# A change to a kernel

A Trainium2 kernel in Tile. Each change is traced through the code before it is run; then its result is given, and at the end why.

## The inputs

From the reference program:

~~~python
D_MODEL = 1024
BATCH = 1
SEQ = 256
DEPTH = 2
D_MIX = D_MODEL
D_CONV = D_MIX // 4
D_LRU = D_MIX // 4
D_ATTN = D_MIX // 2
CONV_KERNEL = 31
LRU_HEADS = 4
LRU_HEAD_DIM = D_LRU // LRU_HEADS
LRU_CONV = 4
LRU_C = 8.0
HEAD_DIM = 64
N_Q_HEADS = D_ATTN // HEAD_DIM
N_KV_HEADS = 2
GQA_REP = N_Q_HEADS // N_KV_HEADS
KV_DIM = N_KV_HEADS * HEAD_DIM
WINDOW = 128
BLOCK = 128
REL_BUCKETS = 32
REL_MAX_DIST = 128
D_FF = 2816
ALPHA = (2.0 * DEPTH) ** 0.25
BETA = (8.0 * DEPTH) ** -0.25
LN_EPS = 1e-5
D_IN = 2 * D_CONV + 2 * D_LRU + D_ATTN + 2 * KV_DIM
DEPTH_2 = 1
GRID_W = 64
CTX_LEN = 256
ATT_HEADS = 8
ATT_KV_HEADS = 2
ATT_GROUPS = ATT_HEADS // ATT_KV_HEADS
ATT_DIM = ATT_HEADS * HEAD_DIM
KV_DIM_2 = ATT_KV_HEADS * HEAD_DIM
ROPE_BASE = 10000.0
ATT_SCALE = HEAD_DIM ** -0.5
NEG_INF = -1e30
RWKV_HEADS = 8
RWKV_DIM = RWKV_HEADS * HEAD_DIM
DECAY_LORA = 64
ICL_LORA = 64
GATE_LORA = 128
GN_EPS = 64e-5
N_EXPERTS = 32
TOP_K = 4
D_EXPERT = D_MODEL
SWIGLU_LIMIT = 7.0
def setup_inputs(seed=0):
    out = dict(first_inputs(seed))
    for name, value in second_inputs(seed + 1).items():
        if name != "x":
            out[name + "_2"] = value
    return out
def setup_inputs(seed=0):
    import zlib
    import numpy as np
    out = dict(_drawn_inputs(seed))
    spreads = {}
    factors = {'conv_dw_b': 3.121,
     'conv_ln_b': 4.797,
     'lru_ba': 6.479,
     'lru_bx': 8.0,
     'attn_sinks': 8.0,
     'g_post_ffn_2': 4.015,
     'att_sinks_2': 8.0,
     'w2_f_2': 3.088,
     'ln_x_b_2': 3.653,
     'b_router_2': 2.857,
     'b_gate_up_2': 8.0,
     'b_down_2': 8.0}
    for name, (base, spread) in spreads.items():
        noise = np.random.default_rng([zlib.crc32(name.encode()), seed]).standard_normal(out[name].shape)
        drawn = base * np.exp(spread * noise) if base else spread * noise
        out[name] = jnp.asarray(drawn.astype(out[name].dtype))
    for name, factor in factors.items():
        out[name] = (out[name] * factor).astype(out[name].dtype)
    return out
~~~

## The kernel

This version passes the check below. Parts that the changes do not touch are left out, as marked.

~~~python
import math
from contextlib import ExitStack
import numpy as np
import concourse.bass as bass
import concourse.tile as tile
from concourse import mybir
from concourse._compat import with_exitstack
F32 = mybir.dt.float32
F32R = mybir.dt.float32r
I32 = mybir.dt.int32
AF = mybir.ActivationFunctionType
ALU = mybir.AluOpType
AX = mybir.AxisListType
PSUM = bass.MemoryType.PSUM
P = 128
D = 1024
DEPTH = 2
DFF = 2816
NB = DFF // 256
ALPHA = (2.0 * DEPTH) ** 0.25
LN_EPS = 1e-5
RMS_EPS = 1e-6
GN_EPS = 64e-5
CK = 31
NEG = -1e30
# ... lines 26 to 31 stand in the diff
C_GPRE, C_N = 103, 111
class Ctx:
    pass
def bc(ap, n, axis):
    s = list(ap.shape)
    idx = [slice(None)] * len(s)
    idx.insert(axis, None)
# ... lines 39 to 45 stand in the diff
    def dump(name, ap):
        if name in dbg:
            nc.sync.dma_start(dbg[name], ap)
    consts = ctx.enter_context(tc.tile_pool(name="consts", bufs=1))
    def const(name, shape, dt=F32, src=None):
        t = consts.tile(shape, dt, name=name)
        if src is not None:
            nc.sync.dma_start(t, src)
        return t
    ident = const("ident", [P, P], src=a["ident"])
    def mm3(o, lh, ll, rh, rl, start, stop):
        T.matmul(o, lh, rh, start=start, stop=False)
        T.matmul(o, lh, rl, start=False, stop=False)
        T.matmul(o, ll, rh, start=False, stop=stop)
    def rstd_of(pool, ssum, scale, eps, tag, n=1):
        v = pool.tile([P, n], F32, name=tag + "v", tag=tag + "v")
        G.tensor_scalar(v, ssum, scale, eps, op0=ALU.mult, op1=ALU.add)
# ... lines 63 to 68 left out
    mods = const("mods", [P, 3, 512])
# ... lines 70 to 73 left out
    xf = [const(f"xf{t}", [P, D]) for t in range(2)]
    class Stream:
# ... lines 76 to 79 left out
        def ensure(self, i):
            while self.n < min(i + 1, len(self.srcs)):
                src = self.srcs[self.n]
                w = src.shape[-1]
# ... lines 84 to 116 left out
    def normed_T(pool, pst, xt, mod, dst_h, dst_l):
        xs = []
# ... lines 119 to 142 left out
    def proj_tok(ps, w, t, hh, hl_, n=256, off=0):
# ... lines 144 to 157 left out
    def wkv(pool, psb, pst, k2, f, s_in, s_out, yT):
# ... lines 159 to 171 left out
        S.activation(rn, rn, AF.Exp, scale=-0.5)
        kkn = pool.tile([P, 4, 256], F32, name="kkn")
        V.tensor_tensor(kkn, kkr, rn, op=ALU.mult)
        AR, BKT, M, kd = [], [], [], []
        PC = pool.tile([P, 2, 4, 4], F32, name="PC")
        for d in range(2):
# ... lines 178 to 229 left out
            for p in range(4):
                for h in range(2):
                    hs = slice(64 * h, 64 * h + 64)
# ... lines 233 to 241 left out
        X = pool.tile([P, 32, 32], F32, name="X", tag="e0")
# ... lines 243 to 314 left out
        for k in range(4):
# ... lines 316 to 341 left out
            for d in range(2):
                for p in range(4):
                    for h in range(2):
                        hs = slice(64 * h, 64 * h + 64)
                        T.matmul(ps[hs, d, p], BK[d][:, cs[d], p, hs], UV[d][:, cs[d], P * p + 64 * h:P * p + 64 * h + 64],
                                 start=True, stop=True)
            if k < 3 or s_out is not None:
                sn = s_out if k == 3 else sts[k % 2]
                for h in range(2):
                    hs = slice(64 * h, 64 * h + 64)
                    src = ps[hs]
                    if st is not None:
                        src = pool.tile([P, 2, 4, 64], F32, name="sa", tag="e0")[hs]
                        V.tensor_tensor(src, ps[hs], st[hs, :, :, h], op=ALU.add)
                    for d in range(2):
                        V.tensor_tensor(sn[hs, d, :, h], src[:, d], bc(PC[hs, d, :, cs[d]], 64, 2), op=ALU.mult)
            if yT is not None:
                py = psb.tile([P, 2, 4, 64], F32, name="wb", tag="wb")
                for d in range(2):
                    for p in range(4):
                        T.matmul(py[:, d, p], st[:, d, p].rearrange("q h i -> q (h i)"), AR[d][:, 4 * p + cs[d], 1],
                                 start=d == p == 0, stop=False, skip_group_check=True)
                        for h in range(2):
                            hs = slice(64 * h, 64 * h + 64)
                            m = 8 * p + 4 * h + cs[d]
                            T.matmul(py[hs, d, p], UV[d][:, cs[d], P * p + 64 * h:P * p + 64 * h + 64], Mv[d][:, m, 1],
                                     start=False, stop=d == 1 and p == 3, skip_group_check=True)
                for d in range(2):
                    dst = yT[:, :, 64 * cs[d]:64 * cs[d] + 64]
                    if k < 2:
                        S.copy(dst, py[:, d])
                    else:
                        V.tensor_tensor(dst, py[:, d], dst, op=ALU.add)
            if k < 3 or s_out is not None:
                st = sn
    def make_rows(mp, ps_pool, tag, rows, which):
        onesel = mp.tile([P, 4, P], F32, name="onesel")
        nc.scalar.dma_start(onesel, a["onesel"])
        for i, o in zip(which, rows):
            j = (3, 4, 2, 5)[i]
            if i:
                gr = mp.tile([P, D], F32, name="grow", tag="grow")
                nc.scalar.dma_start(gr, a["grow"][i - 1:i].to_broadcast([P, D]))
            for hf in range(2):
                r, g = divmod(2 * j + hf, 4)
                s_ = slice(512 * hf, 512 * hf + 512)
                ps = ps_pool.tile([P, 512], F32, name=tag, tag=tag)
                T.matmul(ps, onesel[:, g], mods[:, r], start=True, stop=True)
                if i == 0:
                    V.tensor_copy(o[:, s_], ps)
                elif i == 1:
# ... lines 393 to 399 stand in the diff
        k2 = second_consts(pool)
        with ExitStack() as pm:
            mp = pm.enter_context(tc.tile_pool(name="p0m", bufs=1))
            cT = mp.tile([P, 8, 32], F32, name="cT")
            nc.scalar.dma_start(cT, a["cT"])
            cth = mp.tile([P, 8, 32], F32, name="cth")
            S.activation(cth, cT, AF.Tanh, scale=0.5)
# ... lines 407 to 410 left out
            with ExitStack() as pw:
                wp = pw.enter_context(tc.tile_pool(name="p0w", bufs=4))
                for r in range(3):
                    ps = psb.tile([P, 512], F32, name="wb", tag="wb")
                    for k in range(8):
                        w = wp.tile([P, 2048], F32, name="wada", tag="wada")
# ... lines 417 to 420 left out
                    V.tensor_tensor(mods[:, r], ps, bada[:, r], op=ALU.add)
            pc = pst.tile([P, 512], F32, name="tp", tag="tp")
            for j in range(2):
                for c in range(8):
                    blk = 2 * j + c // 4
                    r, g = divmod(blk, 4)
                    T.matmul(pc[:, 2 * (8 * j + c):2 * (8 * j + c) + 2], mods[:, r, P * (c % 4):P * (c % 4) + P],
                             ident[:, 32 * g:32 * g + 2], start=True, stop=True)
# ... lines 429 to 434 left out
        f = Ctx()
# ... lines 436 to 439 left out
        with ExitStack() as pw:
            hp = pw.enter_context(tc.tile_pool(name="p0h", bufs=1))
            stg = pw.enter_context(tc.tile_pool(name="p0s", bufs=2))
            hlp = pw.enter_context(tc.tile_pool(name="p0l", bufs=2))
            brow = hp.tile([P, 768], F32, name="brow")
            nc.scalar.dma_start(brow, a["brow"].to_broadcast([P, 768]))
# ... lines 446 to 448 left out
            for t in range(2):
                x_ = hp.tile([P, D], F32, name=f"ctx{t}")
                nc.scalar.dma_start(x_, a["ctx"][t * P:(t + 1) * P])
                xt.append(x_)
# ... lines 453 to 460 left out
            for t in range(2):
# ... lines 462 to 464 left out
                V.tensor_tensor(kv, ps[:, :256], brow[:, 512:768], op=ALU.add)
                V.tensor_copy(vall[:, 2 + t], kv[:, P:256])
                ps = pst.tile([P, 512], F32, name="tp", tag="tp")
                T.transpose(ps[:, :P], kv[:, :P], ident)
                V.tensor_copy(kctx[:, t * P:(t + 1) * P], ps[:, :P])
        dump("ckT", f.kT)
        with ExitStack() as pw:
# ... lines 472 to 477 stand in the diff
            nc.sync.dma_start(out[0, t * P:(t + 1) * P], xf[t])
        return
    def block1():
        KF, KM = 0.25 / ALPHA, 1.0 / ALPHA
        EPS = LN_EPS / (ALPHA * ALPHA)
        with ExitStack() as p1:
            per = p1.enter_context(tc.tile_pool(name="p1", bufs=1))
            stg = p1.enter_context(tc.tile_pool(name="p1s", bufs=2))
            hlp = p1.enter_context(tc.tile_pool(name="p1l", bufs=5))
            pac = p1.enter_context(tc.tile_pool(name="p1a", bufs=2, space=PSUM))
            pgu = p1.enter_context(tc.tile_pool(name="p1g", bufs=2, space=PSUM))
            pst = p1.enter_context(tc.tile_pool(name="p1t", bufs=2, space=PSUM))
# ... lines 490 to 501 left out
            def ln_rows(j):
                if j >= 3 * DEPTH or j in lnr:
                    return
                g = per.tile([P, D], F32, name="lng", tag="lng", bufs=1)
                nc.scalar.dma_start(g, a["lng"][j:j + 1].to_broadcast([P, D]))
                b = per.tile([P, D], F32, name="lnb", tag="lnb", bufs=1)
                nc.scalar.dma_start(b, a["lnb"][j:j + 1].to_broadcast([P, D]))
                lnr[j] = (g, b)
            state = [Ctx(), Ctx()]
# ... lines 511 to 520 left out
            def layernorm(t, acc, kap, j, last):
# ... lines 522 to 525 left out
                sm = per.tile([P, 2], F32, name="lns", tag="lns", bufs=2)
                for h in range(2):
                    s_ = slice(512 * h, 512 * h + 512)
# ... lines 529 to 543 left out
            def ffn_gu(l, ph, t, b):
                st = state[t]
                ps = pgu.tile([P, 512], F32, name="gu", tag="gu")
# ... lines 547 to 552 left out
                th = per.tile([P, 256], F32, name="th", tag="th", bufs=2)
# ... lines 554 to 558 left out
            def ffn_ht(t):
                st = state[t]
                pt = pst.tile([P, 4, P], F32, name="tp", tag="tp")
# ... lines 562 to 567 left out
            def ffn_down(l, ph, t, b):
                st = state[t]
                if b == 0:
                    st.acc = pac.tile([P, 2, 512], F32, name="acc", tag="acc")
# ... lines 572 to 587 left out
            mx = Ctx()
            def mixer_consts(l):
# ... lines 590 to 599 left out
                m.hf = per.tile([P, 2, MC_N], F32, name="mch", tag="mch")
# ... lines 601 to 623 left out
                m.hs = per.tile([P, 2, 256], F32, name="hs", tag="hs")
# ... lines 625 to 629 left out
                ps = pgu.tile([P, 512], F32, name="gu", tag="gu")
# ... lines 631 to 646 left out
            def conv_in(l, t):
                m, st = mx, state[t]
                ps = win(l, t, 0)
                th = per.tile([P, 256], F32, name="th", tag="th", bufs=2)
                S.activation(th, ps[:, 256:], AF.Tanh, scale=0.5)
                V.scalar_tensor_tensor(th, th, 1.0, ps[:, :256], op0=ALU.add, op1=ALU.mult)
                pt = pst.tile([P, 4, P], F32, name="tp", tag="tp")
# ... lines 654 to 664 left out
            def conv_out(l, t):
                m, st = mx, state[t]
                pt = pst.tile([P, 4, P], F32, name="tp", tag="tp")
# ... lines 668 to 676 left out
                pt = pst.tile([P, 4, P], F32, name="tp", tag="tp")
# ... lines 678 to 686 left out
            def kv_in(l, t):
# ... lines 688 to 692 left out
                pt = pst.tile([P, 4, P], F32, name="tp", tag="tp")
# ... lines 694 to 696 left out
            def lru(l, t):
# ... lines 698 to 701 left out
                pt = pst.tile([P, 4, P], F32, name="tp", tag="tp")
# ... lines 703 to 715 left out
                gT = per.tile([P, 2, P], F32, name="gT", tag="gT")
# ... lines 717 to 746 left out
            def attn(l, t):
# ... lines 748 to 751 left out
                pt = pst.tile([P, 4, P], F32, name="tp", tag="tp")
# ... lines 753 to 756 left out
                W = P * (t + 1)
                sc = per.tile([P, 8, 256], F32, name="sc", tag="sc")
                for c in range(4):
                    ps = pgu.tile([P, 2, 256], F32, name="gu", tag="gu")
# ... lines 761 to 764 left out
                sm = per.tile([P, 4, 8], F32, name="sm", tag="sm", bufs=2)
# ... lines 766 to 776 left out
                for c in range(4):
                    pp = pgu.tile([P, 4, P], F32, name="gu", tag="gu")
# ... lines 779 to 789 left out
                st.yh = per.tile([P, 8, P], F32R, name="yh", tag=f"xh{t}")
                st.yl = per.tile([P, 8, P], F32R, name="yl", tag=f"xl{t}")
                split(st.yh[:, 4:8], st.yl[:, 4:8], po)
                split(st.yh[:, 2:4], st.yl[:, 2:4], st.av[:, 2])
            def wout(l, t, i):
                st = state[t]
                if i == 3:
                    st.acc = pac.tile([P, 2, 512], F32, name="acc", tag="acc")
                h, l_ = stream.get(base[l, 1] + 7 + 3 - i)
                for c in range(2):
                    for hf in range(2):
                        o = 1024 * c + 512 * hf
                        kk = 2 * i + c
                        mm3(st.acc[:, hf], st.yh[:, kk], st.yl[:, kk], h[:, o:o + 512], l_[:, o:o + 512],
                            i == 3 and c == 0, i == 0 and c == 1)
            def mixer_units(l, t):
# ... lines 806 to 809 left out
                def fin():
                    wout(l, t, 1)
                    wout(l, t, 0)
                    layernorm(t, state[t].acc, KM, 3 * l + 1, False)
                yield fin
            for t in range(2):
                x = xf[t]
# ... lines 817 to 820 left out
                for l in range(DEPTH):
                    yield from ffn_units(l, 0, t)
                    yield from mixer_units(l, t)
                    yield from ffn_units(l, 2, t)
            u0, u1 = list(units(0)), list(units(1))
            for i in range(len(u0) + 1):
                if i < len(u0):
# ... lines 828 to 834 stand in the diff
        return
    def block2(hf):
        with ExitStack() as p2:
            per = p2.enter_context(tc.tile_pool(name="p2", bufs=1))
            psb = p2.enter_context(tc.tile_pool(name="p2b", bufs=4, space=PSUM))
            pst = p2.enter_context(tc.tile_pool(name="p2t", bufs=2, space=PSUM))
            pdb = p2.enter_context(tc.tile_pool(name="p2d", bufs=1, space=PSUM))
            k2 = second_consts(per)
            f = Ctx()
# ... lines 844 to 855 left out
            with ExitStack() as pw:
                hp = pw.enter_context(tc.tile_pool(name="p2h", bufs=1))
                stg = pw.enter_context(tc.tile_pool(name="p2s", bufs=2))
                hlp = pw.enter_context(tc.tile_pool(name="p2l", bufs=2))
                brow = hp.tile([P, 768], F32, name="brow")
                nc.scalar.dma_start(brow, a["brow"].to_broadcast([P, 768]))
                hh = hp.tile([P, 8, 256], F32R, name="hxH")
                hl_ = hp.tile([P, 8, 256], F32R, name="hxL")
                normed_T(hp, pst, xf, 0, hh, hl_)
# ... lines 865 to 932 left out
            with ExitStack() as pw:
                ap_ = pw.enter_context(tc.tile_pool(name="p2a", bufs=1))
# ... lines 935 to 938 left out
                for t in range(2):
                    po = pst.tile([P, 4, P], F32, name="tp", tag="tp")
                    for c in range(4):
# ... lines 942 to 944 left out
                        ob = P - P * t
                        V.tensor_tensor(ps[:, :, ob:ob + P], ps[:, :, ob:ob + P], bc(amask[:, t], 2, 1), op=ALU.add)
                        sm = ap_.tile([P, 5, 2], F32, name="sm2", tag="sm2", bufs=2)
# ... lines 948 to 958 left out
                        for g in range(2):
                            V.tensor_scalar(pr[:, g], pr[:, g], sm[:, 4, g:g + 1], None, op0=ALU.mult)
                            pp = psb.tile([P, 4, P], F32, name="wb", tag="wb")
# ... lines 962 to 1009 left out
            with ExitStack() as pw:
# ... lines 1011 to 1016 left out
                for j in range(8):
                    ps = psb.tile([P, 2, 256], F32, name="wb", tag="wb")
                    h, l = stream.get(j // 2)
                    for i, (yh, yl) in enumerate(((ah, al_), (rh, rl))):
                        for k in range(4):
                            o = 256 * (4 * i + k) + P * (j % 2)
                            T.matmul(ps[:, i], h[:, o:o + P], yh[:, k], start=k == 0, stop=False)
                            T.matmul(ps[:, i], h[:, o:o + P], yl[:, k], start=False, stop=False)
                            T.matmul(ps[:, i], l[:, o:o + P], yh[:, k], start=False, stop=k == 3)
# ... lines 1026 to 1029 left out
                    S.copy(mh[:, j], m0[:, 0])
                    V.tensor_tensor(ml[:, j], m0[:, 0], mh[:, j].bitcast(F32), op=ALU.subtract)
                rows = mp.tile([P, 3, D], F32, name="rows")
                make_rows(mp, pst, "tp", [rows[:, i] for i in range(3)], range(3))
                acc = [[psb.tile([P, 512], F32, name="wb", tag="wb") for h in range(2)] for t in range(2)]
                for i in range(4):
                    h, l = stream.get(4 + i)
                    for t in range(2):
                        for c in range(2):
                            k = 2 * i + c
                            for hf_ in range(2):
                                o = 1024 * c + 512 * hf_
                                mm3(acc[t][hf_], mh[:, k, t * P:(t + 1) * P], ml[:, k, t * P:(t + 1) * P],
                                    h[:, o:o + 512], l[:, o:o + 512], k == 0, k == 7)
                for t in range(2):
                    ss = mp.tile([P, 2], F32, name="mss", tag="mss", bufs=2)
                    junk = mp.tile([P, 512], F32, name="junk", tag="junk", bufs=2)
                    for h in range(2):
                        S.activation(junk, acc[t][h], AF.Square, accum_out=ss[:, h:h + 1])
                    V.tensor_tensor(ss[:, 0:1], ss[:, 0:1], ss[:, 1:2], op=ALU.add)
                    r = rstd_of(mp, ss[:, 0:1], 1.0 / D, 4 * RMS_EPS, f"mr{t}")
                    for h in range(2):
                        s_ = slice(512 * h, 512 * h + 512)
                        V.scalar_tensor_tensor(hf[t][:, s_], acc[t][h], r, rows[:, 2, s_], op0=ALU.mult, op1=ALU.mult)
                    V.tensor_tensor(xf[t], hf[t], xf[t], op=ALU.add)
                    ss = mp.tile([P, 1], F32, name="hss", tag="hss", bufs=2)
                    junk = mp.tile([P, D], F32, name="junk2", tag="junk2", bufs=1)
                    S.activation(junk, xf[t], AF.Square, accum_out=ss)
                    r = rstd_of(mp, ss, 1.0 / D, RMS_EPS, f"hr{t}")
                    V.scalar_tensor_tensor(hf[t], xf[t], r, rows[:, 1], op0=ALU.mult, op1=ALU.mult)
                    V.tensor_tensor(hf[t], hf[t], rows[:, 0], op=ALU.add)
# ... lines 1061 to 1084 stand in the diff
                        T.transpose(ps[:, c], hf[t][:, (4 * q + c) * P:(4 * q + c + 1) * P], ident)
                    (V.tensor_copy if q else S.copy)(hT[:, 4 * q:4 * q + 4], ps)
# ... lines 1087 to 1105 stand in the diff
                sel.append(s_)
            pos, gh = [], []
            for t in range(2):
                ps = pms.tile([P, 512], F32, name="ms", tag="ms")
                T.matmul(ps[:, :NE], tri[:, 0], sel[t], start=True, stop=t == 0)
                if t:
                    T.matmul(ps[:, :NE], tri[:, 1], sel[0], start=False, stop=True)
                po = pool.tile([P, 4, NE], F32, name=f"pos{t}")
                V.scalar_tensor_tensor(po[:, 0], ps[:, :NE], 1.0, sel[t], op0=ALU.add, op1=ALU.mult)
                for g in (3, 2, 1, 0):
                    V.tensor_scalar(po[:, g], po[:, 0], -1.0 - SLOTS * g, None, op0=ALU.add)
                pos.append(po)
                h_ = pool.tile([P, NE], F32, name=f"gh{t}")
                V.tensor_scalar(h_, gates[t][:, :NE], 0.5, None, op0=ALU.mult)
                gh.append(h_)
            ps = pms.tile([P, 512], F32, name="ms", tag="ms")
            for t in range(2):
                T.matmul(ps[:, :NE], tri[:, 1], sel[t], start=t == 0, stop=t == 1)
            cnt = pool.tile([P, NE], I32, name="cnt")
            V.tensor_copy(cnt, ps[:, :NE])
            acc = [[pac.tile([P, 512], F32, name=f"ac{t}{h}") for h in range(2)] for t in range(2)]
# ... lines 1127 to 1205 stand in the diff
                ss = pool.tile([P, 2], F32, name="oss", tag="oss", bufs=2)
                o = pool.tile([P, D], F32, name="orow", tag="orow", bufs=2)
                for h in range(2):
                    S.activation(o[:, 512 * h:512 * h + 512], acc[t][h], AF.Square, accum_out=ss[:, h:h + 1])
                V.tensor_tensor(ss[:, 0:1], ss[:, 0:1], ss[:, 1:2], op=ALU.add)
                r = rstd_of(pool, ss[:, 0:1], 1.0 / D, RMS_EPS, f"or{t}")
                for h in range(2):
                    s_ = slice(512 * h, 512 * h + 512)
                    V.scalar_tensor_tensor(o[:, s_], acc[t][h], r, grow[:, s_], op0=ALU.mult, op1=ALU.mult)
                V.tensor_tensor(o, o, xf[t], op=ALU.add)
                nc.sync.dma_start(out[0, t * P:(t + 1) * P], o)
# ... lines 1217 to 1230 stand in the diff
def rel_bucket():
    qi = np.arange(128)[:, None]
    kj = np.arange(256)[None, :]
    dist = np.maximum(qi - kj + 128, 0)
    large = 16 + (np.log(np.maximum(dist, 1).astype(np.float32) / np.float32(16)) / np.float32(math.log(128 / 16))
                  * np.float32(16)).astype(np.int32)
    return np.where(dist < 16, dist, np.minimum(large, 31)), (qi - kj + 128 >= 0) & (qi - kj + 128 < 128)
def cols(v):
    return np.ascontiguousarray(np.asarray(v).reshape(-1, 128).T)
def layout(i):
# ... lines 1241 to 1243 left out
    o["ident"] = np.eye(128, dtype=f)
    o["x"] = i["x"][0]
    gu = np.stack([i["ffn_w_gate"], i["ffn_w_up"]], 3).reshape(DEPTH, 2, 2, 4, 128, 2, NB, 256)
    o["wgu"] = np.ascontiguousarray(gu.transpose(0, 1, 6, 2, 4, 3, 5, 7)).reshape(DEPTH, 2, NB, 2, 128, 2048)
    wd = i["ffn_w_down"].reshape(DEPTH, 2, NB, 2, 128, 1024)
    o["wd"] = np.ascontiguousarray(wd.transpose(0, 1, 2, 4, 3, 5)).reshape(DEPTH, 2, NB, 128, 2048)
    ph = perm_heads()
    w = i["w_in"][:, :, np.concatenate([np.arange(1024), 1024 + ph, np.arange(1536, 1792)])]
    o["win"] = np.ascontiguousarray(w[:, :, :1536].reshape(DEPTH, 2, 4, 128, 3, 512).transpose(0, 4, 1, 3, 2, 5)).reshape(DEPTH, 6, 128, 2048)
    o["win6"] = np.ascontiguousarray(w[:, :, 1536:].reshape(DEPTH, 8, 128, 256).transpose(0, 2, 1, 3)).reshape(DEPTH, 128, 2048)
    w = i["w_out"][:, np.concatenate([np.arange(512), 512 + ph])].reshape(DEPTH, 4, 2, 128, 1024)[:, ::-1]
    o["wout"] = np.ascontiguousarray(w.transpose(0, 1, 3, 2, 4)).reshape(DEPTH, 4, 128, 2048)
    o["lng"] = i["ln_g"].reshape(-1, D)
    o["lnb"] = i["ln_b"].reshape(-1, D)
# ... lines 1258 to 1260 left out
    assert mc.shape[1] == MC_N
    o["mc"] = np.ascontiguousarray(mc.reshape(DEPTH, MC_N, 2, 128).transpose(0, 3, 2, 1))
    lw = np.zeros((DEPTH, 128, 2, 2, 128), f)
    for g in range(2):
        for j in range(2):
            s_ = slice(64 * j, 64 * j + 64)
            lw[:, s_, g, 0, s_] = i["lru_wa"][:, 2 * g + j]
            lw[:, s_, g, 1, s_] = i["lru_wx"][:, 2 * g + j]
# ... lines 1269 to 1282 left out
    sel = np.zeros((128, 4, 128), f)
# ... lines 1284 to 1288 left out
    att, rw, gt = np.arange(768), 768 + np.arange(1920), 2688 + np.arange(2048)
# ... lines 1290 to 1292 left out
    w = np.concatenate([w, np.zeros((1024, 128), f)], axis=1).reshape(8, 128, 19, 256)
    o["win2"] = np.ascontiguousarray(w.transpose(2, 1, 0, 3)).reshape(19, 128, 2048)
    b_in = i["b_in_2"][0]
    shift_order = np.concatenate([np.arange(1536, 1792), np.arange(512, 1536), np.arange(0, 512), np.arange(1792, 1920)])
    b_cols = np.concatenate([b_in[768:2688][shift_order], np.zeros(768, f), b_in[2688:]])
    vec = [b_cols, i["mu_prev_2"][0][shift_order], i["mu_next_2"][0][shift_order],
           i["w0_f_2"][0], i["w0_b_2"][0], i["a0_f_2"][0], i["a0_b_2"][0],
           i["k_k_2"][0], i["k_a_2"][0], i["r_k_2"][0].reshape(-1), i["ln_x_w_2"][0], i["ln_x_b_2"][0], i["g_pre_mix_2"][0]]
    o["cc"] = np.ascontiguousarray(np.concatenate([cols(v) for v in vec], axis=1))
    assert o["cc"].shape[1] == C_N
    o["brow"] = np.concatenate([b_in[ph], b_in[512:768]])[None]
    for n, s in (("w2p", "w2"), ("a2p", "a2")):
        z = np.zeros((128, 2, 512), f)
# ... lines 1306 to 1314 left out
    tab = np.zeros((2, 256, 2, 2, 16), f)
    for r, x in enumerate((row, col)):
# ... lines 1317 to 1320 left out
    o["rope"] = np.ascontiguousarray(tab.reshape(2, 2, 128, 64).transpose(2, 1, 0, 3))
    q, k = np.arange(128)[:, None], np.arange(128)[None, :]
    o["amask"] = np.stack([np.where(k <= q, 0, NEG), np.where(k >= q, 0, NEG)], 1).astype(f)
    o["sinks2"] = i["att_sinks_2"][:, hp]
    o["g2"] = i["g2_2"][0]
    wu = np.concatenate([i["w_up_att_2"][0][ph], i["w_up_rwkv_2"][0]]).reshape(8, 128, 4, 256)
    o["wup"] = np.ascontiguousarray(wu.transpose(2, 1, 0, 3)).reshape(4, 128, 2048)
    o["wout2"] = np.ascontiguousarray(i["w_out_2"][0].reshape(4, 2, 128, 1024).transpose(0, 2, 1, 3)).reshape(4, 128, 2048)
    o["iota"] = np.ascontiguousarray(np.broadcast_to(np.tile(np.arange(64, dtype=f), 2), (128, 128)))
# ... lines 1330 to 1346 stand in the diff
    from concourse.bass_utils import run_bass_kernel_spmd as _run
    arrays = layout(inputs)
    nc = _bacc.Bacc("TRN2", target_bir_lowering=False, num_devices=1)
    aps = {k: nc.dram_tensor(f"in_{k}", v.shape, mybir.dt.from_np(v.dtype), kind="ExternalInput").ap() for k, v in arrays.items()}
    out = nc.dram_tensor("out_0_dram", (1, 256, D), F32, kind="ExternalOutput").ap()
    with tile.TileContext(nc) as tc:
        program(tc, aps, out)
    r = _run(nc, [{f"in_{k}": v for k, v in arrays.items()}], core_ids=[0])
    return r.results[0]["out_0_dram"]
~~~

## The check

Each version is built for the chip and then run in the instruction-level simulator with its race detector on. The run must end, and the outputs must be finite and agree with the reference within bounds. A version can fail by a data race, a semaphore race, a deadlock, NaN or inf, wrong values, a read of memory that it has not written, or a refusal by the build. The simulator fills memory that was never written with NaN and refuses most reads of bytes that still belong to an earlier tile. Tile gives a tile its slot at its first write; tiles of one tag take their slots in the order in which the code first writes them, while other ready work may be reordered; a deadlock over slots is found when the kernel is built.

## Change 1, to the kernel above

~~~diff
--- before.py
+++ after.py
@@ -26,6 +26,7 @@
 KAP = -0.5 * math.exp(-0.5)
 NE = 32
 SLOTS = 64
+NWE = 14
 MC_CW, MC_CB, MC_G, MC_B, MC_LW, MC_LB, MC_BA, MC_BX, MC_LAM, MC_N = 0, 31, 32, 33, 34, 38, 39, 40, 41, 42
 C_BIN, C_MP, C_MN = 0, 37, 52
 C_W0, C_A0, C_KK, C_KA, C_RK, C_LW, C_LB = 67, 75, 83, 87, 91, 95, 99
@@ -39,7 +40,7 @@
     s.insert(axis, n)
     return ap[tuple(idx)].to_broadcast(s)
 @with_exitstack
-def program(ctx: ExitStack, tc: tile.TileContext, a, out, dbg=None, upto=99):
+def program(ctx: ExitStack, tc: tile.TileContext, a, out, dbg=None, upto=99, only=None):
     nc = tc.nc
     dbg = dbg or {}
     V, S, G, T = nc.vector, nc.scalar, nc.gpsimd, nc.tensor
@@ -393,7 +394,8 @@
                     V.scalar_tensor_tensor(o[:, s_], ps, 1.0, gr[:, s_], op0=ALU.add, op1=ALU.mult)
                 else:
                     V.tensor_tensor(o[:, s_], ps, gr[:, s_], op=ALU.mult)
-    with ExitStack() as p0:
+    def phase0():
+      with ExitStack() as p0:
         pool = p0.enter_context(tc.tile_pool(name="p0", bufs=1))
         psb = p0.enter_context(tc.tile_pool(name="p0b", bufs=4, space=PSUM))
         pst = p0.enter_context(tc.tile_pool(name="p0t", bufs=4, space=PSUM))
@@ -472,6 +474,8 @@
             wk = pw.enter_context(tc.tile_pool(name="p0k", bufs=1))
             wkv(wk, psb, pst, k2, f, None, S0, None)
         dump("S0", S0)
+    if only is None:
+        phase0()
     if upto < 1:
         for t in range(2):
             V.memset(xf[t], 0.0)
@@ -828,7 +832,8 @@
                     u0[i]()
                 if i:
                     u1[i - 1]()
-    block1()
+    if only is None:
+        block1()
     if upto < 2:
         for t in range(2):
             nc.sync.dma_start(out[0, t * P:(t + 1) * P], xf[t])
@@ -1061,24 +1066,30 @@
                     dump(f"hf{t}", hf[t])
     def experts(hf, pool, wp):
         with ExitStack() as p3:
+            px = ExitStack()
+            pp = px.enter_context(tc.tile_pool(name="p3p", bufs=1))
             pac = p3.enter_context(tc.tile_pool(name="p3a", bufs=1, space=PSUM))
             pgu = p3.enter_context(tc.tile_pool(name="p3g", bufs=2, space=PSUM))
             pms = p3.enter_context(tc.tile_pool(name="p3m", bufs=2, space=PSUM))
             iota = pool.tile([P, P], F32, name="iota")
             nc.scalar.dma_start(iota, a["iota"])
-            tri = pool.tile([P, 2, P], F32, name="tri")
+            tri = pp.tile([P, 2, P], F32, name="tri")
             nc.scalar.dma_start(tri, a["tri"])
-            wr = pool.tile([P, 8, NE], F32, name="wr")
+            wr = pp.tile([P, 8, NE], F32, name="wr")
             nc.scalar.dma_start(wr, a["wrouter"])
-            br = pool.tile([P, NE], F32, name="br")
+            br = pp.tile([P, NE], F32, name="br")
             nc.scalar.dma_start(br, a["brouter"].to_broadcast([P, NE]))
-            bgu = pool.tile([P, 2048], F32, name="bgu")
+            bgu = pp.tile([64, 2, 512], F32, name="bgu")
             nc.scalar.dma_start(bgu, a["bgu"])
-            bdn = pool.tile([P, D], F32, name="bdn")
+            bgh = pool.tile([64, 2, 512], F32R, name="bgh")
+            S.copy(bgh, bgu)
+            bgl = pool.tile([64, 2, 512], F32R, name="bgl")
+            V.tensor_tensor(bgl, bgu, bgh.bitcast(F32), op=ALU.subtract)
+            bdn = pp.tile([P, D], F32, name="bdn")
             nc.scalar.dma_start(bdn, a["bdn"])
             gates, sel = [], []
             for t in range(2):
-                hT = pool.tile([P, 8, P], F32, name="hfT", tag="hfT")
+                hT = pp.tile([P, 8, P], F32, name="hfT", tag="hfT")
                 for q in range(2):
                     ps = pms.tile([P, 4, P], F32, name="ms", tag="ms")
                     for c in range(4):
@@ -1087,19 +1098,19 @@
                 ps = pms.tile([P, 512], F32, name="ms", tag="ms")
                 for k in range(8):
                     T.matmul(ps[:, :NE], hT[:, k], wr[:, k], start=k == 0, stop=k == 7)
-                lg = pool.tile([P, NE], F32, name="lg", tag="lg", bufs=2)
+                lg = pp.tile([P, NE], F32, name="lg", tag="lg", bufs=2)
                 V.tensor_tensor(lg, ps[:, :NE], br, op=ALU.add)
-                mx = pool.tile([P, 8], F32, name="mx8", tag="mx8", bufs=2)
+                mx = pp.tile([P, 8], F32, name="mx8", tag="mx8", bufs=2)
                 V.max(mx, lg)
-                s_ = pool.tile([P, NE], F32, name=f"sel{t}")
+                s_ = pp.tile([P, NE], F32, name=f"sel{t}")
                 V.tensor_scalar(s_, lg, mx[:, 3:4], None, op0=ALU.is_ge)
-                ng = pool.tile([P, 1], F32, name="ng", tag="ng", bufs=2)
+                ng = pp.tile([P, 1], F32, name="ng", tag="ng", bufs=2)
                 V.tensor_scalar(ng, mx[:, 0:1], -1.0, None, op0=ALU.mult)
                 S.activation(lg, lg, AF.Exp, bias=ng)
-                sm = pool.tile([P, 1], F32, name="gsum", tag="gsum", bufs=2)
+                sm = pp.tile([P, 1], F32, name="gsum", tag="gsum", bufs=2)
                 V.scalar_tensor_tensor(lg, lg, 1.0, s_, op0=ALU.mult, op1=ALU.mult, accum_out=sm)
                 V.reciprocal(sm, sm)
-                gt = pool.tile([P, P], F32, name=f"gt{t}")
+                gt = pp.tile([P, P], F32, name=f"gt{t}")
                 V.memset(gt, 0.0)
                 V.tensor_scalar(gt[:, :NE], lg, sm, None, op0=ALU.mult)
                 gates.append(gt)
@@ -1127,79 +1138,136 @@
             for t in range(2):
                 ps = pms.tile([P, 512], F32, name="ms", tag="ms")
                 T.transpose(ps[:, :P], gates[t], ident)
-                gT = pool.tile([P, P], F32, name="gTt", tag="gTt")
+                gT = pp.tile([P, P], F32, name="gTt", tag="gTt")
                 V.tensor_copy(gT, ps[:, :P])
                 for h in range(2):
                     T.matmul(acc[t][h], gT, bdn[:, 512 * h:512 * h + 512], start=True, stop=False, skip_group_check=True)
-            def group(e, g, W, last):
-                xs, gT = [], []
+            px.close()
+            def pick(x, e, g):
+                x.oh = []
                 for t in range(2):
-                    s_ = pool.tile([P, SLOTS], F32, name="oh", tag="oh", bufs=4)
-                    V.tensor_scalar(s_, iota[:, :SLOTS], pos[t][:, g, e:e + 1], None, op0=ALU.is_equal)
-                    xs.append(s_)
-                    w_ = pool.tile([P, P], F32, name="ohg", tag="ohg", bufs=4)
-                    V.tensor_scalar(w_, iota, pos[t][:, g, e:e + 1], gh[t][:, e:e + 1], op0=ALU.is_equal, op1=ALU.mult)
-                    gT.append(w_)
-                ps = pms.tile([P, 8, SLOTS], F32, name="ms", tag="ms")
-                for c in range(8):
-                    for t in range(2):
-                        T.matmul(ps[:, c], hf[t][:, c * P:(c + 1) * P], xs[t], start=t == 0, stop=t == 1)
-                xg = pool.tile([P, 8, SLOTS], F32, name="xg", tag="xg", bufs=2)
-                S.copy(xg, ps)
+                    o = pool.tile([P, P], F32, name="oh", tag="oh", bufs=8)
+                    V.tensor_scalar(o, iota, pos[t][:, g, e:e + 1], None, op0=ALU.is_equal)
+                    x.oh.append(o)
+                x.ob = pool.tile([64, 2, SLOTS], F32R, name="ob", tag="ob", bufs=4)
+                V.tensor_copy(x.ob, bc(ident[0:64, e:e + 33:32], SLOTS, 2))
+            def slots(x, e):
                 ps = pms.tile([P, 512], F32, name="ms", tag="ms")
                 for t in range(2):
-                    T.transpose(ps[:, t * P:(t + 1) * P], gT[t], ident)
-                sT = pool.tile([P, 2, P], F32, name="sT", tag="sT", bufs=2)
-                V.tensor_copy(sT, ps[:, :256].rearrange("p (t x) -> p t x", t=2))
-                hT = pool.tile([P, 2, 2, 2, SLOTS], F32, name="eT", tag="eT", bufs=2)
-                onehot = ident[:, e:e + 1].to_broadcast([P, SLOTS])
-                for r in range(2):
-                    ps = pgu.tile([P, 512], F32, name="eg", tag="eg")
+                    T.transpose(ps[:, t * P:(t + 1) * P], x.oh[t], ident)
+                for t in range(2):
+                    T.matmul(ps[:, 256:257], x.oh[t], gh[t][:, e:e + 1], start=t == 0, stop=t == 1)
+                x.sT = pool.tile([P, 2, P], F32R, name="sT", tag="sT", bufs=3)
+                V.tensor_copy(x.sT, ps[:, :256].rearrange("p (t x) -> p t x", t=2))
+                x.gs = pool.tile([P, 1], F32, name="gs", tag="gs", bufs=3)
+                V.tensor_copy(x.gs, ps[:, 256:257])
+            def gather(xs):
+                n = len(xs)
+                xg = pool.tile([P, 8, 2, SLOTS], F32, name="xg", tag="xg", bufs=2)
+                for q in range(2):
+                    ps = pms.tile([P, 4, 2, SLOTS], F32, name="ms", tag="ms")
+                    for c in range(4):
+                        for i, x in enumerate(xs):
+                            for t in range(2):
+                                cc_ = (4 * q + c) * P
+                                T.matmul(ps[:, c, i], hf[t][:, cc_:cc_ + P], x.oh[t][:, :SLOTS], start=t == 0, stop=t == 1)
+                    S.copy(xg[:, 4 * q:4 * q + 4, :n], ps[:, :, :n])
+                for i, x in enumerate(xs):
+                    x.xg = xg[:, :, i]
+            def up(x, e, W, r):
+                ps = pgu.tile([P, 512], F32, name="eg", tag="eg")
+                T.matmul(ps, x.ob.rearrange("p a s -> p (a s)"), bgh[:, r], start=True, stop=False, skip_group_check=True)
+                T.matmul(ps, x.ob.rearrange("p a s -> p (a s)"), bgl[:, r], start=False, stop=False, skip_group_check=True)
+                for k in range(8):
                     for j in range(2):
-                        b = 2 * r + j
-                        T.matmul(ps[64 * j:64 * j + 64], onehot, bgu[:, 512 * b:512 * b + 512], start=True, stop=False)
-                    for k in range(8):
-                        for j in range(2):
-                            T.matmul(ps[64 * j:64 * j + 64], xg[:, k], W[2 * r + j][:, 512 * k:512 * k + 512],
-                                     start=False, stop=k == 7)
-                    gg = pool.tile([P, 256], F32, name="gg", tag="gg", bufs=2)
-                    V.tensor_scalar(gg, ps[:, :256], 7.0, None, op0=ALU.min)
-                    th = pool.tile([P, 256], F32, name="eth", tag="eth", bufs=2)
-                    S.activation(th, gg, AF.Tanh, scale=0.5 * 1.702)
-                    uu = pool.tile([P, 256], F32, name="uu", tag="uu", bufs=2)
-                    V.tensor_scalar(uu, ps[:, 256:], 7.0, -7.0, op0=ALU.min, op1=ALU.max)
-                    V.scalar_tensor_tensor(gg, th, 1.0, gg, op0=ALU.add, op1=ALU.mult)
-                    V.scalar_tensor_tensor(gg, uu, 1.0, gg, op0=ALU.add, op1=ALU.mult)
-                    pt = pms.tile([P, 512], F32, name="ms", tag="ms")
-                    for j in range(2):
-                        T.transpose(pt[:, j * P:(j + 1) * P], gg[:, j * P:(j + 1) * P], ident)
-                    S.copy(hT[:, r], pt[:, :256].rearrange("p (j b s) -> p j b s", j=2, b=2))
+                        w = W[4 * r + 2 * j + k // 4]
+                        T.matmul(ps[64 * j:64 * j + 64], x.xg[:, k], w[:, 512 * (k % 4):512 * (k % 4) + 512],
+                                 start=False, stop=k == 7, skip_group_check=True)
+                gg = pool.tile([P, 256], F32, name="gg", tag="gg", bufs=2)
+                V.tensor_scalar(gg, ps[:, :256], 7.0, None, op0=ALU.min)
+                th = pool.tile([P, 256], F32, name="eth", tag="eth", bufs=2)
+                S.activation(th, gg, AF.Tanh, scale=0.5 * 1.702)
+                uu = pool.tile([P, 256], F32, name="uu", tag="uu", bufs=2)
+                V.tensor_scalar(uu, ps[:, 256:], 7.0, -7.0, op0=ALU.min, op1=ALU.max)
+                V.scalar_tensor_tensor(gg, th, 1.0, gg, op0=ALU.add, op1=ALU.mult)
+                V.scalar_tensor_tensor(gg, uu, 1.0, gg, op0=ALU.add, op1=ALU.mult)
+                x.h = getattr(x, "h", {})
+                x.h[r] = gg
+            def turn(x, r):
+                pt = pms.tile([P, 512], F32, name="ms", tag="ms")
+                for j in range(2):
+                    T.transpose(pt[:, j * P:(j + 1) * P], x.h[r][:, j * P:(j + 1) * P], ident)
+                if r == 0:
+                    x.hT = pool.tile([P, 2, 2, 2, SLOTS], F32, name="eT", tag="eT", bufs=2)
+                S.copy(x.hT[:, r], pt[:, :256].rearrange("p (j b s) -> p j b s", j=2, b=2))
+            def down(x, W):
                 ps = pgu.tile([P, 512], F32, name="eg", tag="eg")
                 for k in range(8):
                     r, b, j = k // 4, (k // 2) % 2, k % 2
                     for h in range(2):
-                        T.matmul(ps[64 * h:64 * h + 64], hT[:, r, j, b], W[4 + h][:, 512 * k:512 * k + 512],
+                        w = W[8 + 2 * h + k // 4]
+                        T.matmul(ps[64 * h:64 * h + 64], x.hT[:, r, j, b], w[:, 512 * (k % 4):512 * (k % 4) + 512],
                                  start=k == 0, stop=k == 7)
-                y = pool.tile([P, 512], F32, name="ey", tag="ey", bufs=2)
-                V.tensor_copy(y, ps)
+                x.yh = pool.tile([P, 512], F32R, name="yh", tag="eyh", bufs=2)
+                S.activation(x.yh, ps, AF.Copy, scale=x.gs)
+                x.yl = pool.tile([P, 512], F32R, name="yl", tag="eyl", bufs=2)
+                V.scalar_tensor_tensor(x.yl, ps, x.gs, x.yh.bitcast(F32), op0=ALU.mult, op1=ALU.subtract)
+            def scatter(x, last):
                 for t in range(2):
                     for h in range(2):
                         hs = slice(64 * h, 64 * h + 64)
-                        T.matmul(acc[t][h], sT[hs, t], y[hs], start=False, stop=last, skip_group_check=True)
+                        T.matmul(acc[t][h], x.sT[hs, t], x.yh[hs], start=False, stop=False, skip_group_check=True)
+                        T.matmul(acc[t][h], x.sT[hs, t], x.yl[hs], start=False, stop=last, skip_group_check=True)
+            def more(e, g, W):
+                x = Ctx()
+                pick(x, e, g)
+                gather([x])
+                slots(x, e)
+                for r in range(2):
+                    up(x, e, W, r)
+                for r in range(2):
+                    turn(x, r)
+                down(x, W)
+                scatter(x, False)
+            Ws = {}
+            def load(n):
+                while len(Ws) < min(n, 12 * NE):
+                    i = len(Ws)
+                    w = wp.tile([P, 2048], F32, name="ew", tag="ew")
+                    nc.sync.dma_start(w, a["wexp"][i // 12, i % 12])
+                    Ws[i] = w
+            X = {}
+            def prepare(e):
+                if e >= NE:
+                    return
+                for i in (e, e + 1):
+                    X[i] = Ctx()
+                    pick(X[i], i, 0)
+                gather([X[e], X[e + 1]])
+            prepare(0)
             for e in range(NE):
-                W = []
-                for j in range(6):
-                    w = wp.tile([P, 4096], F32, name="ew", tag="ew")
-                    nc.sync.dma_start(w, a["wexp"][e, j])
-                    W.append(w)
-                group(e, 0, W, e == NE - 1)
+                x = X[e]
+                load(12 * e + NWE)
+                W = [Ws[12 * e + j] for j in range(12)]
+                up(x, e, W, 0)
+                up(x, e, W, 1)
+                if e:
+                    scatter(X[e - 1], False)
+                slots(x, e)
+                turn(x, 0)
+                if e % 2:
+                    prepare(e + 1)
+                turn(x, 1)
+                down(x, W)
                 n = nc.values_load(cnt[0:1, e:e + 1], min_val=0, max_val=256)
                 with tc.If(n > SLOTS):
-                    group(e, 1, W, e == NE - 1)
+                    more(e, 1, W)
                     with tc.If(n > 2 * SLOTS):
-                        group(e, 2, W, e == NE - 1)
+                        more(e, 2, W)
                         with tc.If(n > 3 * SLOTS):
-                            group(e, 3, W, e == NE - 1)
+                            more(e, 3, W)
+            scatter(X[NE - 1], True)
+            pool = p3.enter_context(tc.tile_pool(name="p3q", bufs=1))
             grow = pool.tile([P, D], F32, name="gmoe")
             make_rows(pool, pms, "ms", [grow], [3])
             for t in range(2):
@@ -1217,14 +1285,20 @@
     with ExitStack() as p3:
         pool = p3.enter_context(tc.tile_pool(name="p3", bufs=1))
         hf = [pool.tile([P, D], F32, name=f"hf{t}") for t in range(2)]
-        block2(hf)
+        if only == 3:
+            for t in range(2):
+                nc.sync.dma_start(hf[t], a["t_hf"][t])
+                nc.sync.dma_start(xf[t], a["t_xf"][t])
+            nc.sync.dma_start(mods, a["t_mods"])
+        else:
+            block2(hf)
         if upto < 3:
             for t in range(2):
                 nc.sync.dma_start(out[0, t * P:(t + 1) * P], hf[t])
             return
         with ExitStack() as pw:
             ep = pw.enter_context(tc.tile_pool(name="p3e", bufs=1))
-            wp = pw.enter_context(tc.tile_pool(name="p3w", bufs=6))
+            wp = pw.enter_context(tc.tile_pool(name="p3w", bufs=NWE))
             experts(hf, ep, wp)
 def perm_heads():
     return np.concatenate([np.arange(64) + 64 * (g * 4 + c) for c in range(4) for g in range(2)])
@@ -1330,17 +1404,16 @@
     o["tri"] = np.stack([q < k, np.ones((128, 128))], 1).astype(f)
     o["wrouter"] = np.ascontiguousarray(i["w_router_2"][0].reshape(8, 128, NE).transpose(1, 0, 2))
     o["brouter"] = i["b_router_2"]
-    b = np.zeros((128, 2048), f)
-    b[:NE] = i["b_gate_up_2"][0].reshape(NE, 4, 256, 2).transpose(0, 1, 3, 2).reshape(NE, 2048)
-    o["bgu"] = b
+    b = i["b_gate_up_2"][0].reshape(NE, 2, 2, 256, 2).transpose(2, 0, 1, 4, 3)
+    o["bgu"] = np.ascontiguousarray(b).reshape(64, 2, 512)
     b = np.zeros((128, D), f)
     b[:NE] = i["b_down_2"][0]
     o["bdn"] = b
-    we = np.empty((NE, 6, 128, 8, 512), f)
-    gu = i["w_gate_up_2"][0].reshape(NE, 8, 128, 4, 256, 2)
-    we[:, :4] = gu.transpose(0, 3, 2, 1, 5, 4).reshape(NE, 4, 128, 8, 512)
-    we[:, 4:] = i["w_down_2"][0].reshape(NE, 8, 128, 2, 512).transpose(0, 3, 2, 1, 4)
-    o["wexp"] = we.reshape(NE, 6, 128, 4096)
+    we = np.empty((NE, 12, 128, 4, 512), f)
+    gu = i["w_gate_up_2"][0].reshape(NE, 2, 4, 128, 4, 256, 2)
+    we[:, :8] = gu.transpose(0, 4, 1, 3, 2, 6, 5).reshape(NE, 8, 128, 4, 512)
+    we[:, 8:] = i["w_down_2"][0].reshape(NE, 2, 4, 128, 2, 512).transpose(0, 4, 1, 3, 2, 5).reshape(NE, 4, 128, 4, 512)
+    o["wexp"] = we.reshape(NE, 12, 128, 2048)
     return o
 def kernel(**inputs):
     import concourse.bacc as _bacc
~~~

### Trace

1. Hunks in order.
   - Adds `NWE = 14` and an `only=None` argument.
   - Wraps the opening block in `phase0()` and guards `phase0()` and `block1()` with `only is None`.
   - `experts`: a new SBUF pool `p3p` on its own stack `px` holds the router tiles. `bgu` shrinks to [64,2,512] and gains float32r halves `bgh`/`bgl`. `px.close()` follows the `gT`/`bdn` matmuls.
   - `group` is split into `pick`, `slots`, `gather`, `up`, `turn`, `down`, `scatter`, `more`. Tags are oh(8), ob(4), sT(3), gs(3), xg(2), gg/eth/uu(2), eT(2), eyh/eyl(2).
   - Weights become 12 tiles of [128,2048] per expert, loaded two tiles ahead. A pool `p3q` is opened at the end.
   - The caller gets an `only == 3` branch and `bufs=NWE`. The host layouts of `bgu` and `wexp` change.

2. `phase0` scope. Does a name assigned inside it now fail to reach later code? `block2` makes its own `k2` and `f`. `mods` and `xf` are consts outside. `S0`, `kctx` and `vall` are used in `phase0`, but their definitions are not printed, and lines 70 to 73 beside `mods` are left out. No printed line shows a lost name. With the default `only`, both calls run.

3. Host bias layout. `b_gate_up_2` becomes (NE, r, j, 256, 2), transposed to (j, NE, r, 2, 256), so row 32j+e holds `[r, 512]`. The one-hot is `bc(ident[0:64, e:e+33:32], SLOTS, 2)`. For e=0 the columns are 0 and 32; for e=31 they are 31 and 63. So `ob[:, j, s]` is 1 only at row 32j+e, and output row 64j+s receives that row. Both agree.

4. Host weights. Gate/up goes to (NE, b, half, 128, 4, 2, 256), index 2b+half with b=2r+j; the kernel reads `W[4 * r + 2 * j + k // 4]`, column `512 * (k % 4)`. Down goes to (NE, h, half, …); the kernel reads `W[8 + 2 * h + k // 4]`. They match. `a["wexp"][i // 12, i % 12]` is [128,2048], the tile's shape.

5. Weight slots. e=0 loads tiles 0 to 13. e=1 loads up to 26, so 12 new tiles: 12 and 13 stay live, and the twelve of e=0 free after its last `more`, which precedes these loads in code. e=31 asks for 386, capped at 384. Live tiles never exceed 14.

6. Do `up`'s matmuls accumulate properly? The bias matmul has `start=True`, K=64, M=128, N=512, so it writes the whole bank on four quadrants. The Trainium skill's PSUM page states that such a matmul clears the bank's written bits and sets them for what it writes. The second bias matmul and both 64-row column groups then add with `start=False`. The operand pairs are both float32r or both float32. `ob` comes from `V.tensor_copy`, `bgh` from `S.copy`, `bgl` from a subtract, each into a float32r tile.

7. `slots`. Transposes fill columns 0 to 255, then two matmuls write column 256. Does the later `start` destroy the transposes? It clears bits, not data (same page), and nothing accumulates on those columns again. `gs[p]` is `gh` summed over the one-hot; `iota` repeats 0..63, so rows s and 64+s both get the half gate, matching `down`'s output rows 64h+s. Shapes are [P,1].

8. `down`'s tail. ScalarE writes `yh` from PSUM with `AF.Copy` and a [P,1] scale, and the ScalarE page allows scale as a per-partition pointer. `yl` has one PSUM input, `ps`, with `yh` in SBUF, as VectorE needs. Thus yh+yl carries ps·gs, and the old gating through `ohg` is replaced. `sT` holds exact 0/1 values.

9. `scatter`. Row half h always writes `acc[t][h]`, so the two row tiles target different banks; the collision warning for row tiles sharing a bank is not met. Only the final `scatter(X[NE - 1], True)` stops the groups. Each `X[e-1]` is scattered once, at e, and 31 at the end.

10. `gather`. A pair fills [4,2,64], which is 2048 bytes, one bank. Each group's two matmuls are adjacent, so a later `start` clears bits only of finished groups. For `more`, n=1: only `[:, :, :1]` is read, and `xg` index 1 is neither written nor read.

11. Slot deadlock around `more`. At odd e the order is `prepare(e+1)`, then up to three `more`. `xg` has 2 slots: the new pair holds one, and the old pair's last reader `up(x, e, W, 1)` precedes. Each `more` takes the other and finishes with it. Would strict rotation put the second `more` on the pair's slot? Yes: pair in A, first `more` in B, second in A, whose readers come after the If. But Tile is described as allocating slots from a free pool, so B is taken again. Likewise `oh`: 4 live plus 2 ≤ 8; `ob`: 2 plus 1 ≤ 4; `eyh`/`eyl`: `X[e]` plus one = 2, with `X[e-1]` scattered earlier; `sT`: 2 ≤ 3.

12. Main path. `gg` holds r=0 and r=1 until the two `turn` calls; 2 slots. `eg`: two `up` tiles read into `gg`/`uu` before `down`. PSUM: 4 accumulators + 2 + 2 = 8 banks. `prepare` at e=1 makes X[2], X[3]; at e=31 it returns. `X[e]` exists before each use.

13. `px.close()`. Readers of `tri`, `wr`, `br`, `bgu`, `bdn`, `sel`, `gates` and `gTt` all appear before it. `pos`, `gh`, `cnt`, `iota`, `bgh`, `bgl` stay in `pool`. It closes before the PSUM pools opened after it, but it is the top SBUF pool, above `p3w`. Rebinding `pool` to `p3q` happens after the last call of the nested functions, so the closures are unaffected.

14. Space, bytes per partition. The persistent `ep` tiles: bgh+bgl 8192, oh 4096, ob 2048, sT 3072, xg 8192, gg/eth/uu 6144, eT 4096, y halves 8192, iota 512, pos 1024, gh/cnt/gs about 480; about 46050. `p3w` is 14·8192 = 114688, `hf` 8192. `p3q`: gmoe 4096, onesel 2048, grow 4096, orow 8192, small about 200; about 18630. `p3p` is near 16 to 17 KiB and does not coexist with it. Sum 187560; ident, mods and xf add 14848, giving 202408. The SBUF page gives about 212992 usable. About 10.5 KB remains for left-out consts; if `S0` (4096), `kctx` (1024) and `vall` (2048) lie there, roughly 3 KB is left. The total cannot be closed exactly.

15. Weighing. Indices, flags, lifetimes and operand rules close. The riskiest new access is `more`'s `xg` beside the prepared pair, closed by sequential use of one free slot. The remaining doubts are SBUF space, with left-out consts, and the out-of-order pool close. The forecast is that the version passes.

Verdict before the run: it passes the check (chance of passing: 77 in 100).

### Result

The version deadlocked.

~~~text
DeadlockException: Deadlock detected!
Tile ew_12848 (needed by I-12849, InstDMACopy from kernel.py::1237) is waiting for a slot of tag 'ew' (without tag= or offset=, a tile's tag is its name) of pool 'p3w' (bufs=14); all of that tag's slots are held by ew_12326, ew_12328, ew_12330, ew_12332, ew_12334, ew_12336, ew_12338, ew_12340, ew_12342, ew_12344, ew_12346, ew_12348, ew_12350, ew_12352.
Tile xg_12468 (needed by I-12461, BassTileConditionalBlock from kernel.py::1263) is waiting for a slot of tag 'xg' (without tag= or offset=, a tile's tag is its name) of pool 'p3e' (bufs=2); only 1 of that tag's slots is held (by xg_12289), but this control-flow block can't start until as many are free as its body uses.
If the tiles on a line above must be live at the same time, raise bufs= for their tag or give some of them another tag.
  line 1425, in kernel: with tile.TileContext(nc) as tc:
~~~

## Trying a fix

The block at line 1263 (I-12461, `with tc.If(n > SLOTS):`) needs `xg`, bufs=2; `xg_12289` holds one slot. That is the pair tile of `prepare(0)`: `gather([X[e], X[e + 1]])` keeps it live for expert 1's `up`, which follows the block. The three nested `more` calls write three `xg` tiles, so the block evidently claims both slots. `ew_12848` is the consequence: all 14 `ew` slots wait for expert 0's block. By the same count, `oh` and `ob` fall short once expert 1 has prepared a pair, and `sT`, `eyh`, `eyl` because `X[e]` is scattered after the block. The repair below keeps prepared tiles out of the block's tags. Raising bufs may raise the claim too and costs space; dividing the existing slots does not.

~~~diff
--- before.py
+++ after.py
@@ -1145,10 +1145,11 @@
             px.close()
             def pick(x, e, g):
+                x.m = "m" if g else ""
                 x.oh = []
                 for t in range(2):
-                    o = pool.tile([P, P], F32, name="oh", tag="oh", bufs=8)
+                    o = pool.tile([P, P], F32, name="oh", tag="oh" + x.m, bufs=4)
                     V.tensor_scalar(o, iota, pos[t][:, g, e:e + 1], None, op0=ALU.is_equal)
                     x.oh.append(o)
-                x.ob = pool.tile([64, 2, SLOTS], F32R, name="ob", tag="ob", bufs=4)
+                x.ob = pool.tile([64, 2, SLOTS], F32R, name="ob", tag="ob" + x.m, bufs=2)
                 V.tensor_copy(x.ob, bc(ident[0:64, e:e + 33:32], SLOTS, 2))
             def slots(x, e):
@@ -1158,5 +1159,5 @@
                 for t in range(2):
                     T.matmul(ps[:, 256:257], x.oh[t], gh[t][:, e:e + 1], start=t == 0, stop=t == 1)
-                x.sT = pool.tile([P, 2, P], F32R, name="sT", tag="sT", bufs=3)
+                x.sT = pool.tile([P, 2, P], F32R, name="sT", tag="sT" + x.m, bufs=2 if x.m else 1)
                 V.tensor_copy(x.sT, ps[:, :256].rearrange("p (t x) -> p t x", t=2))
                 x.gs = pool.tile([P, 1], F32, name="gs", tag="gs", bufs=3)
@@ -1164,5 +1165,5 @@
             def gather(xs):
                 n = len(xs)
-                xg = pool.tile([P, 8, 2, SLOTS], F32, name="xg", tag="xg", bufs=2)
+                xg = pool.tile([P, 8, n, SLOTS], F32, name="xg", tag="xg" + xs[0].m, bufs=2 if xs[0].m else 1)
                 for q in range(2):
                     ps = pms.tile([P, 4, 2, SLOTS], F32, name="ms", tag="ms")
@@ -1209,7 +1210,7 @@
                         T.matmul(ps[64 * h:64 * h + 64], x.hT[:, r, j, b], w[:, 512 * (k % 4):512 * (k % 4) + 512],
                                  start=k == 0, stop=k == 7)
-                x.yh = pool.tile([P, 512], F32R, name="yh", tag="eyh", bufs=2)
+                x.yh = pool.tile([P, 512], F32R, name="yh", tag="eyh" + x.m, bufs=1)
                 S.activation(x.yh, ps, AF.Copy, scale=x.gs)
-                x.yl = pool.tile([P, 512], F32R, name="yl", tag="eyl", bufs=2)
+                x.yl = pool.tile([P, 512], F32R, name="yl", tag="eyl" + x.m, bufs=1)
                 V.scalar_tensor_tensor(x.yl, ps, x.gs, x.yh.bitcast(F32), op0=ALU.mult, op1=ALU.subtract)
             def scatter(x, last):
~~~

Every tag from which the block takes new tiles then has all its slots released by earlier code. On the main path one `xg`, one `sT`, one `eyh` and one `eyl` suffice, since each last reader precedes the next write; `oh` needs 4 and `ob` 2. The byte total is unchanged: `xg` becomes 4096 plus twice 2048. The risks are the single `eyhm` and `eylm` slots across nested blocks, and a value fault that the deadlock hid. A pass is likely. Chance of passing: 80 in 100.

The patched version passed the check.

The run confirms that keeping prepared tiles out of the block's tags cures the deadlock, in the check only, since the patched version was not run on a chip. The `oh`, `ob`, `sT`, `eyh` and `eyl` splits were not tested alone. The main path gives up spare slots of `xg`, `sT`, `eyh` and `eyl`. "all 14 `ew` slots wait for expert 0's block" holds directly for twelve of them only: tiles 12 and 13 wait for expert 1's `up` and for expert 1's own block, which reads them last.

## Why change 1 failed

The message carries the rule: a control-flow block "can't start until as many are free as its body uses". Its slots are claimed before the body starts, so sequential use inside the body does not help when too few are free at entry.

The cycle closes through the weights. Expert 1's `up(x, e, W, 0)` reads indices 12 to 15, while `load(14)` stopped at 13. So the block waits for `xg`, `xg` for that `up`, `up` for weights, and the weights for the block.

Before the change, `group(e, 0, …)` had finished with its `xg` before the If, and no gather was carried across it.

On a chip. The build stops while the instructions are being ordered, so no program exists and nothing reaches a chip.

The trace in hindsight. Step 11 went wrong: "`more` takes the other and finishes with it". It assumed that each nested `more` gets its slot when reached. Step 15 rested on the same reading. Step 5 counted 14 live weight tiles correctly, but treated expert 0's release after the If as harmless, without asking what the If itself waits for.

Asking at e=0 which tiles outlive the If, and what their last readers need, would have shown it: the pair's readers, expert 1's two `up` calls, need indices 14 to 19, which `load(12 * e + NWE)` has not loaded.

Step 11's sums for `eyh`, `eyl`, `sT`, `oh` and `ob` add one `more` at a time to the live tiles. If the claim is the body's whole count up to `bufs`, all five fall short as well. The message names none of them, and the patched version separates all five together with `xg`, so the run does not show which were needed. The byte sums of step 14 recount correctly, and the patched version leaves them unchanged.

To carry over. When a change keeps a tile live across a `tc.If` whose body draws on the same tag, count the slots that the whole body, nested blocks included, needs free before it starts, at most `bufs` of each tag. Then check whether the held tile's last reader must itself wait for that block, through slots that the block releases or through any other dependency.
